# A change to a kernel

A Trainium2 kernel in raw Bass. Each change is traced through the code before it is run; then its result is given, and at the end why.

## The inputs

From the reference program:

~~~python
D_MODEL = 1024
BATCH = 1
SEQ = 512
DEPTH = 1
DEC_BATCH = 8
DEC_SEQ = 1
PAST_LEN = 4096
PAGE_SIZE = 128
A_GROUPS = 4
A_GROUP_W = 128
A_WIDTH = A_GROUPS * A_GROUP_W
CHUNK = 128
B_HEADS = 8
B_HEAD_DIM = 64
B_WIDTH = B_HEADS * B_HEAD_DIM
MOBA_BLOCK = 256
MOBA_TOPK = 3
Q_CHUNK = 8
MIX_WIDTH = A_WIDTH + B_WIDTH
IN_WIDTH = 3 * A_WIDTH + 4 * B_WIDTH
SPLIT_AT = (A_WIDTH, 2 * A_WIDTH, 3 * A_WIDTH, 3 * A_WIDTH + B_WIDTH,
            3 * A_WIDTH + 2 * B_WIDTH, 3 * A_WIDTH + 3 * B_WIDTH)
EPS = 1e-6
NEG = -1e30
kernel_name = "hymba_sgu_moba_alibi_step"
_drawn_inputs = setup_inputs
def setup_inputs(seed: int = 0) -> dict:
    key = jax.random.key(seed)
    ks = jax.random.split(key, 16)
    n_pages = PAST_LEN // PAGE_SIZE
    n_used = DEC_BATCH * n_pages
    n_phys = (n_used * 5 + 3) // 4
    perm = jax.random.permutation(ks[0], n_phys)
    page_table = perm[:n_used].reshape(DEC_BATCH, n_pages).astype(jnp.int32)
    nrm = jax.random.normal
    return {
        "x_prompt": nrm(ks[1], (BATCH, SEQ, D_MODEL), jnp.float32),
        "x_sample": nrm(ks[2], (DEC_BATCH, DEC_SEQ, D_MODEL), jnp.float32),
        "cache_k": nrm(ks[3], (DEPTH, n_phys, PAGE_SIZE, B_HEADS, B_HEAD_DIM), jnp.float32),
        "cache_v": nrm(ks[4], (DEPTH, n_phys, PAGE_SIZE, B_HEADS, B_HEAD_DIM), jnp.float32),
        "page_table": page_table,
        "g_pre": 1.0 + 0.05 * nrm(ks[5], (DEPTH, D_MODEL), jnp.float32),
        "w_in": nrm(ks[6], (DEPTH, D_MODEL, IN_WIDTH), jnp.float32) * D_MODEL ** -0.5,
        "sgu_gain": 1.0 + 0.05 * nrm(ks[7], (DEPTH, A_GROUPS, A_GROUP_W), jnp.float32),
        "sgu_w": nrm(ks[8], (DEPTH, A_GROUPS, CHUNK, CHUNK), jnp.float32) * CHUNK ** -0.5,
        "sgu_b": 1.0 + 0.1 * nrm(ks[9], (DEPTH, A_GROUPS, CHUNK), jnp.float32),
        "g_branch_a": 1.0 + 0.05 * nrm(ks[10], (DEPTH, A_WIDTH), jnp.float32),
        "g_branch_b": 1.0 + 0.05 * nrm(ks[11], (DEPTH, B_WIDTH), jnp.float32),
        "w_out": nrm(ks[12], (DEPTH, MIX_WIDTH, D_MODEL), jnp.float32) * MIX_WIDTH ** -0.5,
        "g_post": 1.0 + 0.05 * nrm(ks[13], (DEPTH, D_MODEL), jnp.float32),
    }
def setup_inputs(seed=0):
    import zlib
    import numpy as np
    out = dict(_drawn_inputs(seed))
    spreads = {}
    factors = {}
    for name, (base, spread) in spreads.items():
        noise = np.random.default_rng([zlib.crc32(name.encode()), seed]).standard_normal(out[name].shape)
        drawn = base * np.exp(spread * noise) if base else spread * noise
        out[name] = __import__('jax').numpy.asarray(drawn.astype(out[name].dtype))
    for name, factor in factors.items():
        out[name] = (out[name] * factor).astype(out[name].dtype)
    return out
~~~

## The kernel

This version passes the check below. Parts that the changes do not touch are left out, as marked.

~~~python
import concourse.bass as bass
import concourse.mybir as mybir
from contextlib import ExitStack
F32 = mybir.dt.float32
BF16 = mybir.dt.bfloat16
I32 = mybir.dt.int32
U32 = mybir.dt.uint32
ALU = mybir.AluOpType
ACT = mybir.ActivationFunctionType
AX = mybir.AxisListType
P = 128
D = 1024
KC = D // P
SEQ = 512
NT = SEQ // P
B = 8
H, HD = 8, 64
W = 512
G = 4
PAST = 4096
PAGE = 128
NPAGE = PAST // PAGE
BLK = 256
NB = PAST // BLK
TOP = 3
SQUARED = {"pj": ("va",), "sfd": ("va", "ga")}
ROWS = PAGE // 2
EPS = 1e-6
SCALE = HD ** -0.5
NEG = -1e30
RING = 2048
SLOPES = [2.0 ** -(h + 1) for h in range(H)]
CHUNKS = ["k", "q", "v", "u", "va", "ga", "gb"]
COL = {"u": 0, "va": 1, "ga": 2, "q": 3, "k": 4, "v": 5, "gb": 6}
SUMS = 6
PARTS = 4
def v_queue(b, k):
    if b < B - 1:
        return "POOL" if k == TOP - 1 else "SP"
    return ("SP", "POOL", "ACT")[k]
def make_plan():
    pairs = [(h, i) for h in range(H) for i in range(NT)]
    last = QUARTERS - 1
    lanes, spans, needs, rank = {}, {}, {}, {}
    def lane(eng, name, priority):
        lanes[eng, name] = []
        rank[eng, name] = priority
    def add(eng, name, s, lasts, *deps):
        lanes[eng, name].append(s)
        spans[eng, s] = lasts
        needs[eng, s] = deps
    for eng, names in (("PE", "gate score first attention side sample project"), ("ACT", "weight square score exp turn sample side evacuate squares fetch"),
                       ("DVE", "first " + DVE_LANES), ("POOL", POOL_LANES), ("SP", "spread rows fetch gather"),
                       ("Q", "weight key value")):
        for i, name in enumerate(names.split()):
            lane(eng, name, i)
    def project(s, lasts, *deps):
        add("PE", "project", s, lasts, *deps)
    def spj(c):
        weights = [("Q", ("w", c, WP - 1))] if c else [("Q", ("w0", x)) for x in range(QUARTERS)]
        add("PE", "sample", ("spj", c), 2.0, *weights, *([("ACT", ("sfd", c - 1))] if c else [("DVE", ("xs",))]))
        add("ACT", "sample", ("spj", c), 0.6, ("PE", ("spj", c)), *([("DVE", ("sfd", 4))] if c == 5 else []))
    def sfd(c):
# ... lines 64 to 78 left out
        if name == "va":
            add("SP", "rows", ("vns",), 0.5, ("DVE", ("sfd", c)))
    def kt(t):
        add("PE", "side", ("kt", t), 0.5, ("ACT", ("pj", 0, t)))
        add("ACT", "side", ("kt", t), 0.6, ("PE", ("kt", t)))
    def sg(t):
        add("PE", "side", ("sg", t), 1.05, ("DVE", ("pj", 4, t)))
        add("DVE", "groups", ("sg", t), 1.3, ("PE", ("sg", t)))
        add("ACT", "squares", ("sq", 0, t), 0.8, ("DVE", ("sg", t)))
        if t == NT - 1:
            add("POOL", "root", ("root", 0), 1.2, ("ACT", ("sq", 0, t)))
# ... lines 90 to 163 left out
    def turn_y(t):
        for half in range(2):
            project(("yt", t, half), 0.5, ("DVE", ("pj", 6, t)))
            add("DVE", "out", ("yt", t, half), 0.7, ("PE", ("yt", t, half)))
    def out(t, half):
        for x in range(QUARTERS):
            s = ("op", t, half) if x == last else ("op0", t, half, x)
            project(s, TILE_US / QUARTERS, *([("DVE", ("yt", t, 1)), ("Q", ("w", 7 + half, WP - 1))] if x == 0 else []))
        add("ACT", "evacuate", ("op", t, half), 0.8, ("PE", ("op", t, half)))
        add("DVE", "out", ("op", t, half), 0.8, ("ACT", ("op", t, half)), ("ACT", ("res",)))
        if half == 1:
            add("POOL", "root", ("op", t, 1), 1.0, ("DVE", ("op", t, 1)))
            add("DVE", "scale", ("opf", t), 1.3, ("POOL", ("op", t, 1)))
            add("SP", "rows", ("yrow", t), 0.5, ("DVE", ("opf", t)))
    for t in range(NT):
        turn_y(t)
        if t >= 1:
            out(t - 1, 0)
    out(NT - 1, 0)
    for t in range(NT):
        out(t, 1)
    for a in range(len(pairs) + 2):
        if a < len(pairs):
            h, i = pairs[a]
            s = ("qk", h, i)
            add("PE", "attention", s, 0.15 + 0.22 * (i + 1), ("ACT", ("kt", NT - 1)), ("DVE", ("pj", 1, NT - 1)),
                ("ACT", ("pj", 2, NT - 1)), ("DVE", ("wt",)))
            deps = [("PE", ("ptr",) + pairs[a - 2])] if a >= 2 else []
            add("DVE", "attention", s, 0.4 + 0.27 * (i + 1), ("PE", s), *deps)
            add("ACT", "exp", s, 0.5 + 0.11 * (i + 1), ("DVE", s))
        if 1 <= a <= len(pairs):
            h, i = pairs[a - 1]
            s = ("ptr", h, i)
            add("PE", "attention", s, 0.06 + 0.12 * (i + 1), ("ACT", ("qk", h, i)))
            deps = [("PE", ("pv",) + pairs[a - 3])] if a >= 3 else []
            add("ACT", "turn", s, 0.25 + 0.11 * (i + 1), ("PE", s), *deps)
        if a >= 2:
            h, i = pairs[a - 2]
            s = ("pv", h, i)
            deps = [("DVE", ("pv", h - 1, NT - 1))] if i == 0 and h >= 1 else []
            add("PE", "attention", s, 0.1 + 0.23 * (i + 1), ("ACT", ("ptr", h, i)), *deps)
            if i == NT - 1:
                add("DVE", "norm", s, 0.7, ("PE", s), *([("SP", ("krow", NT))] if h == 0 else []))
    add("ACT", "fetch", ("res",), 2.5, ("PE", ("pv", H - 1, NT - 1)), ("SP", ("vrow", NT)))
    for b in range(B):
        for n in range(NB):
            deps = [("DVE", ("ex", b - 1, PARTS - 1))] if b else []
            if n >= FLIGHT:
                deps.append(("Q", ("k", b, n - FLIGHT)))
            add("POOL", "load", ("ld", b, n), 1.25, *deps)
            add("Q", "key", ("k", b, n), KEY_US, ("POOL", ("ld", b, n)))
            deps = [("Q", ("k", b, n))]
# ... lines 216 to 269 left out
        before = [("ACT", ("ffd", half - 1))] if half else []
# ... lines 271 to 273 left out
        add("ACT", "score", ("ffd", half), 1.4, ("PE", ("ffd", half)))
    add("DVE", "tail", ("ffd", 0), 0.1, ("ACT", ("ffd", 1)))
    add("POOL", "tiny", ("ffd", 1), 1.0, ("DVE", ("ffd", 0)))
    add("DVE", "tail", ("ffd", 1), 1.5, ("POOL", ("ffd", 1)))
    banks = {"pa": [], "sb": [], "dc": []}
    def bank(s):
        kind = s[0]
        if kind in ("pj0", "op0") and s[3] == 0:
            return "pa", 2, (("DVE" if kind == "op0" or s[1] == 1 else "ACT"), (kind[:-1],) + s[1:3])
        if kind in ("xn", "xs", "rr", "wt", "kt", "sg", "qk", "ptr", "yt", "spj", "sfd", "fin2", "fop", "ffd"):
            freed = "DVE" if kind in ("xn", "xs", "wt", "sg", "qk", "yt", "fin2") else "ACT"
            return "sb", 3, (freed, ("fin2b",) if kind == "fin2" else s)
        if kind in ("bc", "mt", "mb", "pv0", "pv1", "sn", "fin0"):
            freed = {"pv0": "ACT", "pv1": "ACT"}.get(kind, "DVE")
            return "dc", 1, (freed, ("fin0b",) if kind == "fin0" else s)
        return None
    clock = dict(PLAN_START)
    ends, plan = {}, {eng: [] for eng, _ in lanes}
    for early, at in LANDED:
        ends["Q", early] = at
    heads = {x: 0 for x in lanes}
    table = "copy"
    reach = {"gate": MARGIN, "score": MARGIN, "spread": MARGIN}
    while True:
        best = None
        for x, line in lanes.items():
            if heads[x] == len(line):
                continue
            eng, s = x[0], line[heads[x]]
            deps = list(needs[eng, s])
            if eng == "PE" and bank(s):
                kind, size, _ = bank(s)
                if len(banks[kind]) >= size:
                    deps.append(banks[kind][-size])
            if any(d not in ends for d in deps):
                continue
            ready = max([ends[d] + (0.0 if d[0] == eng else LAG) for d in deps] + [0.0])
            hold = reach.get(x[1], 0.0) if eng == "PE" else 0.0
            if s[0] == "gs" and s[2] < G - 1:
                hold = EARLY_SUMS
            if eng == "POOL" and x[1] == "root" and s[0] != "op":
                hold = ROOT_HOLD
            start = max(clock[eng], ready + hold)
            key = (start if start > clock[eng] + SLACK else clock[eng], rank[x], start)
# ... lines 318 to 325 left out
            fn = {"qk": "exp", "fin0": "exp"}.get(s[0], table)
            if s[0] == "mb":
                fn = "exp"
            if s[0] in ("pj", "sfd"):
                fn = {"u": "gelu", "va": "gelu", "ga": "silu", "gb": "silu"}.get(CHUNKS[s[1]], table)
            lasts += 1.3 * (fn != table)
            table = fn
        if eng == "PE" and bank(s):
            banks[bank(s)[0]].append(bank(s)[2])
        clock[eng] = start + lasts
        ends[eng, s] = clock[eng] + {"Q": LANDS}.get(eng, 0.0)
        plan[eng].append(s)
        heads[x] += 1
    left = {x: line[heads[x]] for x, line in lanes.items() if heads[x] < len(line)}
    assert not left, left
    return plan
FLIGHT, WP, EARLY_SUMS, ROOT_HOLD, LANDS = 5, 4, 1.5, 3.0, 1.5
PLAN_START = {"PE": 3.6, "ACT": 2.8, "DVE": 1.0, "POOL": 6.3, "SP": 18.0, "Q": 12.0}
LANDED = [(("x", 0), 4.3), (("x", 1), 10.5), (("x", 2), 12.5), (("x", 3), 14.5), (("xs",), 5.5), (("w", 1, WP - 1), 31.0),
          (("w0", 0), 5.8), (("w0", 1), 7.2), (("w0", 2), 8.6), (("w0", 3), 10.0)]
TILE_US, KEY_US, LAG, MARGIN, SLACK, QUARTERS = 7.4, 1.65, 0.25, 1.2, 0.05, 4
DVE_LANES = "score gate attention groups norm out scale sample tail"
POOL_LANES = "root tiny load fetch"
def hymba_kernel(nc, x_prompt, x_sample, cache_k, cache_v, page_table, g_pre, w_in, sgu_gain, sgu_w,
                 sgu_b, g_branch_a, g_branch_b, w_out, g_post,
                 y_prompt, y_sample, k_prompt, v_prompt, k_sample, v_sample, sgu_v_sample):
    PLAN = make_plan()
    ORDER = PLAN
    pa_use, sb_use = {}, {}
    for s in ORDER["PE"]:
        if s[0] in ("pj0", "op0") and s[3] == 0:
            pa_use[(s[0][:-1],) + s[1:3]] = len(pa_use)
        if s[0] == "xn":
            sb_use[s + (0,)] = len(sb_use)
            sb_use[s + (1,)] = len(sb_use)
        if s[0] in ("xs", "rr", "spj", "sfd", "wt", "kt", "sg", "qk", "ptr", "yt", "fin2", "fop", "ffd"):
            sb_use[s] = len(sb_use)
    n_phys = cache_k.shape[1]
    k_rows = cache_k.rearrange("l g (p r) h d -> (l g p) (r h d)", r=2)
    v_pages = cache_v.rearrange("l g (p r) h d -> (l g) p r (h d)", r=2)
    x_rows = x_prompt.rearrange("b (t p) d -> (b t) p d", p=P)
    xs_rows = x_sample.rearrange("b t d -> (b t) d")
    y_rows = y_prompt.rearrange("b (t p) d -> (b t) p d", p=P)
    ys_rows = y_sample.rearrange("b t d -> (b t) d")
    kp_rows = k_prompt.rearrange("l b (t p) h d -> (l b t) p (h d)", p=P)
    vp_rows = v_prompt.rearrange("l b (t p) h d -> (l b t) p (h d)", p=P)
    ks_rows = k_sample.rearrange("l b t h d -> (l b t) (h d)")
# ... lines 373 to 376 left out
    q_rows = nc.dram_tensor("q_rows", [B, W], F32, kind="Internal").ap()
    ctx = ExitStack()
    with ctx:
        def sb(name, shape, dt=F32):
            return ctx.enter_context(nc.sbuf_tensor(name, shape, dt))
        def pb(name):
            return ctx.enter_context(nc.psum_tensor(name, [P, 512], F32))
        def sem(name):
            return ctx.enter_context(nc.semaphore(name))
        K = sb("K", [P, NB, 2, W])
        hT = sb("hT", [P, KC, SEQ])
        wbuf = sb("wbuf", [P, 2, KC, W])
        qT = sb("qT", [P, 4, SEQ])
        kT = sb("kT", [P, 4, SEQ])
        v = sb("v", [P, NT, W])
        yb = sb("yb", [P, NT, W])
        ya = sb("ya", [P, NT, W])
        vn = sb("vn", [P, 2, W])
        V = sb("V", [P, H * TOP, 2, HD])
# ... lines 396 to 403 left out
        pT = sb("pT", [P, 2, NT, P])
# ... lines 405 to 422 left out
        obs = sb("obs", [B, W])
        osb = sb("osb", [P, 2, 2 * HD])
        denr = sb("denr", [1, B, H])
        w00 = sb("w00", [B, G])
        b00 = sb("b00", [B, G])
        msum = sb("msum", [P, 48])
        rstd = sb("rstd", [P, 48])
        smax = sb("smax", [P, 2])
        ssum = sb("ssum", [P, H, NT])
        rinv = sb("rinv", [P, NT])
        kidx = sb("kidx", [P, B, NB], U32)
        poff = sb("poff", [P, 1])
        ptbf = sb("ptbf", [P, B, NB, 2])
        iota16 = sb("iota16", [H, NB])
        g16 = sb("g16", [H, G, 4])
        top8 = sb("top8", [H, 8])
        topi = sb("topi", [H, 8], U32)
        vals = sb("vals", [H, TOP, 3])
        oneh = sb("oneh", [H, TOP, NB])
# ... lines 442 to 450 left out
        MT = sb("MT", [H, B])
# ... lines 452 to 459 left out
        PA = [pb("PA0"), pb("PA1")]
        SB = [pb("SB0"), pb("SB1"), pb("SB2")]
        PO = pb("PO")
        DC = pb("DC")
        GB = pb("GB")
# ... lines 465 to 478 left out
        s_dve = sem("dve_done")
# ... lines 480 to 489 left out
        po_free = sem("po_free")
        s_ptused = sem("p_transposed_used")
# ... lines 492 to 495 left out
        s_pexp = sem("prompt_exp_ready")
# ... lines 497 to 528 left out
        def ones(rows, cols):
            return one[0:rows, :].broadcast_to([rows, cols])
# ... lines 531 to 541 left out
        WCH = len(CHUNKS) + 2
        krow_t = [yb[:, t, :] for t in range(NT)]
        def w_src(c):
            if c < len(CHUNKS):
                o = COL[CHUNKS[c]] * W
                return w_in_v[:, :, o:o + W]
            return w_out_v[:, :, (c - len(CHUNKS)) * W:(c - len(CHUNKS) + 1) * W]
        def w_wait(eng, c):
            if c == 0:
                for x in range(QUARTERS):
                    eng.wait_ge(s_w0[x], 16)
            elif c % 2 == 0:
                eng.wait_ge(s_w[0], 16 * WP * (c // 2))
            else:
                eng.wait_ge(s_w[1], 16 * WP * (c // 2 + 1))
        def load_w(eng, c, x):
            kcs = slice(x * KC // WP, (x + 1) * KC // WP)
            eng.dma_start(wbuf[:, c % 2, kcs, :], w_src(c)[:, kcs, :]).then_inc(s_w[c % 2], 16)
        def pa_full_wait(eng, step):
            n = pa_use[step]
            eng.wait_ge(pa_full[n % 2], n // 2 + 1)
        def pa_evac_wait(eng, step):
            n = pa_use[step]
            eng.wait_ge(pa_free[n % 2], n // 2 + 1)
        def pa_begin(eng, step):
            n = pa_use[step]
            if n >= 2:
                eng.wait_ge(pa_free[n % 2], n // 2)
            return PA[n % 2]
        def sb_full_wait(eng, step):
            n = sb_use[step]
            eng.wait_ge(sb_full[n % 3], n // 3 + 1)
        def sb_evac_wait(eng, step):
            n = sb_use[step]
            eng.wait_ge(sb_free[n % 3], n // 3 + 1)
        def sb_begin(eng, step):
            n = sb_use[step]
            if n >= 3:
                eng.wait_ge(sb_free[n % 3], n // 3)
            return SB[n % 3]
        def sb_bank(step):
            return SB[sb_use[step] % 3]
        def sb_filled(ins, step):
            ins.then_inc(sb_full[sb_use[step] % 3], 1)
        def sb_emptied(ins, step):
            ins.then_inc(sb_free[sb_use[step] % 3], 1)
        ms_no, rs_no, mso_no = {}, {}, {}
        for s in ORDER["ACT"]:
# ... lines 590 to 619 left out
        def sum_rows(eng, b, n):
            eng.wait_ge(s_k[n], 16 * (b + 1))
            if n < SUMS and b >= 1:
                eng.wait_ge(s_scr, b)
            if n in (4, 5) and b == 0:
                sb_full_wait(eng, ("xs",))
            if n >= SUMS:
                eng.wait_ge(s_gs, G * b + (n - SUMS) // 4 + 1)
            eng.tensor_tensor(ksum[:, n % SUMS, :], K[:, n, 0, :], K[:, n, 1, :], ALU.add).then_inc(s_dsum, 1)
        def wait_v(eng, b, hh):
            by_pool = sum(v_queue(x, k) == "POOL" for x in range(b + 1) for k in range(TOP))
            eng.wait_ge(s_v[hh], 16 * 4 * 2 * (TOP * (b + 1) - by_pool))
            if by_pool:
                eng.wait_ge(s_vp[hh], 16 * 4 * 2 * by_pool)
        def wait_v_free(eng, b, hh):
            if b >= 1:
                eng.wait_ge(dc_full, dc_use[(f"pv{hh}", b - 1)] + 1)
        @block.sync
        def _(sp):
            def load_x(t):
                sp.dma_start(x_tile[t], x_rows[t].rearrange("p (a b) -> p a b", a=2)).then_inc(s_xt[t], 16)
# ... lines 641 to 716 left out
        def _(pool):
            n_pool = [0]
            def link(ins):
                n_pool[0] += 1
                ins.then_inc(s_pool, 1)
                pool.wait_ge(s_pool, n_pool[0])
            pool.dma_start(ptb.rearrange("p b n j -> p (b n j)"),
                           page_table.rearrange("(a b) n -> a (b n)", a=1).broadcast_to([P, B * NPAGE])).then_inc(s_pt, 16)
            link(pool.memset(ident[:, :], 0.0))
            pool.affine_select(out=ident[:, :], in_=ident[:, :], compare_op=ALU.not_equal, fill=1.0,
# ... lines 727 to 737 left out
            def make_kidx():
                pool.wait_ge(s_pt, 16)
                link(pool.tensor_copy(ptbf[:, :, :, :], ptb))
                for j in range(2):
                    p0 = j * ROWS
                    link(pool.tensor_scalar(kidx[p0:p0 + ROWS, :, :], ptbf[p0:p0 + ROWS, :, :, j], float(ROWS),
                                            poff[p0:p0 + ROWS, 0:1], ALU.mult, ALU.add))
                link(pool.memset(one[:, :], 1.0))
                link(pool.memset(win[:, :], 0.0))
                link(pool.memset(win[:, 31:32], 1.0))
                link(pool.memset(g128[:, :], 0.0))
                pool.memset(selw[:, :], 0).then_inc(s_ones, 1)
            def load_k(m):
                b, n = divmod(m, NB)
                pool.indirect_dma_start(K[:, n, :, :].rearrange("p r w -> p (r w)"), None, k_rows,
                                        bass.IndirectOffsetOnAxis(ap=kidx[:, b, n:n + 1], axis=0)
                                        ).then_inc(s_k[n], 16)
            def make_rstd(s, rows, col, n=1):
                if s[0] == "op":
                    pool.wait_ge(s_mso, mso_no[s])
                elif s[0] == "ffd":
                    pool.wait_ge(s_mso, mso_no[("ffd", 0)])
                else:
                    pool.wait_ge(s_ms, ms_no[("sq", s[1], NT - 1) if s[0] == "root" else s])
                at = slice(col, col + n)
                link(pool.tensor_scalar_add(rstd[0:rows, at], msum[0:rows, at], EPS))
                pool.tensor_tensor(rstd[0:rows, at], rstd[0:rows, at], nhalf[0:rows, 0:n], ALU.pow).then_inc(s_rs, 1)
            def make_constants():
                link(pool.iota(alibi[:, :], [[1, SEQ]], base=-(SEQ - P), channel_multiplier=-1,
# ... lines 767 to 823 left out
        def _(pe):
            pe.wait_ge(s_ident, 1)
            def dc_begin(s):
                if dc_use[s] >= 1:
                    pe.wait_ge(dc_free, dc_use[s])
            def sample_partials(s, w, src):
                bank = sb_begin(pe, s)
                for kc in range(KC):
                    j = kc % 4
                    last = pe.matmul(bank[32 * j:32 * j + 32, :], src[:, kc, :], w[:, kc, :],
                                     start=(kc < 4), stop=(kc >= 4), tile_position=(0, 32 * j))
                sb_filled(last, s)
            for s in ORDER["PE"]:
# ... lines 837 to 859 left out
                elif kind in ("pj0", "pj"):
# ... lines 861 to 865 left out
                    if x == 0:
                        if t == 0 and c >= 1:
                            w_wait(pe, c)
                        if c == 0:
                            for half in range(2):
                                sb_evac_wait(pe, ("xn", t, half))
                        pa_begin(pe, ("pj", c, t))
                    for kc in range(x * KC // QUARTERS, (x + 1) * KC // QUARTERS):
# ... lines 874 to 880 left out
                elif kind == "spj":
                    c = s[1]
                    w_wait(pe, c)
                    if c == 0:
                        sb_evac_wait(pe, ("xs",))
                    sample_partials(s, wbuf[:, c % 2, :, :], hTs)
                elif kind in ("sfd", "ffd"):
                    if s == ("sfd", 0):
                        pe.wait_ge(s_fold, 1)
                    sb_evac_wait(pe, ("spj" if kind == "sfd" else "fop", s[1]))
                    bank = sb_begin(pe, s)
                    sb_filled(pe.matmul(bank[0:B, :], fold[:, :], spart[:, :], start=True, stop=True), s)
# ... lines 893 to 906 left out
                    sb_filled(last, s)
                elif kind == "sg":
                    t = s[1]
                    pe.wait_ge(s_vn, t + 1)
                    bank = sb_begin(pe, s)
                    for g in range(G):
                        last = pe.matmul(bank[:, g * P:(g + 1) * P], wsT[:, g, :],
                                         vn[:, t % 2, g * P:(g + 1) * P], start=True, stop=True)
                    sb_filled(last, s)
                elif kind == "qk":
                    h, i = s[1], s[2]
                    if (h, i) == (0, 0):
                        for t in range(NT):
                            pa_evac_wait(pe, ("pj", 1, t))
                            sb_evac_wait(pe, ("kt", t))
                    bank = sb_begin(pe, s)
                    o = 64 * (h % 2)
                    sb_filled(pe.matmul(bank[:, 0:(i + 1) * P], qT[o:o + HD, h // 2, i * P:(i + 1) * P],
                                        kT[o:o + HD, h // 2, 0:(i + 1) * P], start=True, stop=True,
                                        tile_position=(o, 0)), s)
                elif kind == "ptr":
                    h, i = s[1], s[2]
                    a = h * NT + i
                    pe.wait_ge(s_pexp, a + 1)
                    bank = sb_begin(pe, s)
                    for jt in range(i + 1):
                        last = pe.transpose(bank[:, jt * P:(jt + 1) * P], pr[:, a % 2, jt * P:(jt + 1) * P], ident[:, :])
                    sb_filled(last, s)
                elif kind == "pv":
                    h, i = s[1], s[2]
                    a = h * NT + i
                    sb_evac_wait(pe, ("ptr", h, i))
                    if a == 0:
                        for t in range(NT):
                            pa_evac_wait(pe, ("pj", 2, t))
                    if i == 0 and h >= 1:
                        pe.wait_ge(po_free, h)
                    for jt in range(i + 1):
                        last = pe.matmul(PO[:, i * HD:(i + 1) * HD], pT[:, a % 2, jt, :],
                                         v[:, jt, h * HD:(h + 1) * HD], start=(jt == 0), stop=(jt == i))
                    last.then_inc(s_ptused, 1)
                elif kind == "yt":
                    t, half = s[1], s[2]
                    pe.wait_ge(s_ydone, NT + t + 1)
                    bank = sb_begin(pe, s)
                    src = (ya if half == 0 else yb)
                    for i in range(4):
                        last = pe.transpose(bank[:, i * P:(i + 1) * P], src[:, t, i * P:(i + 1) * P], ident[:, :])
                    sb_filled(last, s)
                elif kind in ("op0", "op"):
# ... lines 957 to 960 left out
                    if x == 0:
                        if t == 0:
                            w_wait(pe, c)
                        for hf in range(2):
                            sb_evac_wait(pe, ("yt", t, hf))
                        pa_begin(pe, ("op", t, half))
                    for kc in range(x * KC // QUARTERS, (x + 1) * KC // QUARTERS):
# ... lines 968 to 987 left out
                elif kind == "bc":
                    dc_begin(s)
                    pe.wait_ge(s_spr, s[1] + 1)
                    pe.matmul(DC[:, 0:H * TOP], ones(H, P), spread[:, :, :].rearrange("p a b -> p (a b)"),
                              start=True, stop=True).then_inc(dc_full, 1)
                elif kind == "mt":
                    dc_begin(s)
                    pe.wait_ge(s_mxr, s[1] + 1)
                    pe.transpose(DC[0:H, 0:P], mx[:, :], ident[:, :]).then_inc(dc_full, 1)
                elif kind == "mb":
                    dc_begin(s)
                    pe.wait_ge(s_dgm, s[1] + 1)
                    pe.matmul(DC[:, 0:H], ones(H, P), dgm[:, :], start=True, stop=True).then_inc(dc_full, 1)
                elif kind in ("pv0", "pv1"):
                    b, hh = s[1], int(kind[2])
# ... lines 1003 to 1028 left out
                elif kind == "fop":
                    c = len(CHUNKS) + s[1]
                    w_wait(pe, c)
                    sb_evac_wait(pe, ("fin2",))
                    sample_partials(s, wbuf[:, c % 2, :, :], hTs)
        @block.scalar
        def _(act):
            act.dma_start(gpre[:, :], g_pre.rearrange("l (k p) -> p (l k)", p=P),
                          allow_slow_non_contiguous=True).then_inc(s_gpre, 16)
            act.dma_start(xs_sb, xs_rows).then_inc(s_xs, 16)
            n_act = [0]
            def link(ins):
                n_act[0] += 1
                ins.then_inc(s_act, 1)
                act.wait_ge(s_act, n_act[0])
            squared = []
            wide_junk = pT[:, 0, :, :].rearrange("p a q -> p (a q)").bitcast(BF16)
            def mean_square(src, rows, col, width, n, done, at=0):
                if squared and at == 0:
                    act.wait_ge(*squared[-1])
                squared.append((done, n))
                out = wide_junk if src.shape[-1] > W else junk
                return act.activation(out[0:rows, at:at + src.shape[-1]], src, ACT.Square,
                                      scale=float(width) ** -0.5, accum_out=msum[0:rows, col:col + 1])
            n_ms, n_sq = [0], [0]
            def mean_squares(src, rows, col, width):
                n_ms[0] += 1
                mean_square(src, rows, col, width, n_ms[0], s_ms).then_inc(s_ms, 1)
            def group_squares(src, rows, col):
                n_ms[0] += 1
                for g in range(G):
                    last = mean_square(src[:, g * P:(g + 1) * P], rows, col + g, P, n_ms[0], s_ms, at=g * P)
                last.then_inc(s_ms, 1)
            def half_square(src, rows, col):
                n_sq[0] += 1
                mean_square(src, rows, col, D, n_sq[0], s_sq).then_inc(s_sq, 1)
            for s in ORDER["ACT"]:
# ... lines 1066 to 1071 left out
                if kind == "res":
                    act.wait_ge(s_ptused, H * NT)
                    act.wait_ge(s_vrow_stored, 16 * (NT + 1))
                    for t in range(NT):
                        act.dma_start(xres[t], x_rows[t].rearrange("p (a b) -> p a b", a=2)).then_inc(s_xres, 16)
                    act.dma_start(gpost, g_post.broadcast_to([P, D])).then_inc(s_xres, 16)
                if kind == "xn":
                    t = s[1]
# ... lines 1080 to 1084 left out
                elif kind == "rr":
                    sb_full_wait(act, s)
                    sb_emptied(act.copy(rrow, sb_bank(s)[:, :]), s)
                elif kind == "pj":
# ... lines 1089 to 1091 left out
                    if name == "va" and t >= 2:
                        sb_full_wait(act, ("sg", t - 2))
                    if name == "ga" and t < 2:
                        sb_full_wait(act, ("sg", NT - 2 + t))
                    if name in ("ga", "gb") and (name, t) not in (("ga", 0), ("ga", 1)):
                        act.wait_ge(s_ydone, (c - 5) * NT + t - 1)
                    if name == "k":
                        act.wait_ge(s_rs, rs_no[("xn", t)])
                    pa_full_wait(act, s)
                    bank = PA[n % 2][:, :]
                    dst, fn, sc_ = {"k": (yb[:, t, :], ACT.Copy, rstd[:, t:t + 1]),
# ... lines 1103 to 1105 left out
                                    "gb": (vn[:, t % 2, :], ACT.Silu, rstd[:, t:t + 1])}[name]
                    act.activation(dst, bank, fn, scale=sc_).then_inc(pa_free[n % 2], 1)
                    if name == "va":
                        act.wait_ge(pa_free[n % 2], n // 2 + 1)
                        group_squares(vn[:, t % 2, :], P, 8 + 4 * t)
                elif kind == "sq":
                    t = s[2]
                    if s[1] == 0:
                        sb_evac_wait(act, ("sg", t))
                        mean_squares(ya[:, t, :], P, 24 + t, W)
                    else:
                        act.wait_ge(po_free, H)
                        mean_squares(yb[:, t, :], P, 28 + t, W)
                elif kind == "sfd":
                    c = s[1]
                    name = CHUNKS[c]
                    if c == 0:
                        act.wait_ge(s_rs, rs_no[("xs",)])
                    sb_full_wait(act, s)
                    if name == "ga":
                        act.wait_ge(s_vns_stored, 16)
# ... lines 1127 to 1132 left out
                                    "ga": (vns, ACT.Silu, rstd[0:B, 4:5]), "gb": (ks, ACT.Silu, rstd[0:B, 4:5])}[name]
                    sb_emptied(act.activation(dst[:, :], sb_bank(s)[0:B, :], fn, scale=sc_), s)
                    if name == "va":
                        sb_evac_wait(act, s)
                        group_squares(vns[:, :], B, 32)
                    if name == "ga":
                        mean_squares(yas[:, :], B, 36, W)
                elif kind == "qk":
                    h, i = s[1], s[2]
                    a = h * NT + i
                    act.wait_ge(s_pmax, a + 1)
                    act.activation(pr[:, a % 2, 0:(i + 1) * P], pr[:, a % 2, 0:(i + 1) * P], ACT.Exp,
                                   bias=smax[:, a % 2:a % 2 + 1], accum_out=ssum[:, h, i:i + 1]).then_inc(s_pexp, 1)
                elif kind == "ptr":
                    h, i = s[1], s[2]
                    a = h * NT + i
                    sb_full_wait(act, s)
                    if a >= 2:
                        act.wait_ge(s_ptused, a - 1)
                    sb_emptied(act.copy(pT[:, a % 2, 0:i + 1, :],
                                        sb_bank(s)[:, 0:(i + 1) * P].rearrange("p (j q) -> p j q", q=P)), s)
                elif kind == "fetch":
                    b, hh, k = s[1:]
                    act.wait_ge(s_sel, b + 1)
                    wait_v_free(act, b, hh)
# ... lines 1158 to 1166 left out
                elif kind in ("spj", "fop"):
                    c = s[1] if kind == "spj" else len(CHUNKS) + s[1]
                    sb_full_wait(act, s)
                    if kind == "spj" and CHUNKS[c] == "ga":
                        act.wait_ge(s_yas, 1)
                    sb_emptied(act.copy(spart[:, :], sb_bank(s)[:, :]), s)
                elif kind == "kt":
                    t = s[1]
                    sb_full_wait(act, s)
                    sb_emptied(act.copy(kT[:, :, t * P:(t + 1) * P],
                                        sb_bank(s)[:, :].rearrange("p (f q) -> p f q", f=4)), s)
                elif kind in ("pv0", "pv1"):
# ... lines 1179 to 1182 left out
                    if hh == 1:
                        act.copy(denr[0:1, b, :], DC[0:1, 2 * HD:2 * HD + H])
                    act.copy(osb[:, b % 2, hh * HD:(hh + 1) * HD], DC[:, hh * HD:(hh + 1) * HD]).then_inc(dc_free, 1)
                elif kind == "fin0":
                    act.wait_ge(s_fin0, 1)
# ... lines 1188 to 1191 left out
                elif kind == "ffd":
                    half = s[1]
                    sb_full_wait(act, s)
                    dst = (yas if half == 0 else obs)
                    sb_emptied(act.copy(dst[:, :], sb_bank(s)[0:B, :]), s)
# ... lines 1197 to 1199 left out
        def _(dve):
            n_dve = [0]
            def link(ins):
                n_dve[0] += 1
                ins.then_inc(s_dve, 1)
                dve.wait_ge(s_dve, n_dve[0])
            def rstd_wait(s):
                dve.wait_ge(s_rs, rs_no[s])
            for s in ORDER["DVE"]:
                kind = s[0]
                if kind == "wt":
                    dve.wait_ge(s_const, 1)
                    dve.wait_ge(s_small, 16 * 6)
                    sb_full_wait(dve, s)
                    sb_emptied(dve.tensor_copy(wsT[:, :, :], sb_bank(s)[:, :].rearrange("p (g t) -> p g t", g=G)), s)
                elif kind == "xn":
                    t = s[1]
                    for half in range(2):
                        at = s + (half,)
                        sb_full_wait(dve, at)
                        if t == 0 and half == 0:
                            dve.wait_ge(s_gpre, 16)
# ... lines 1222 to 1225 left out
                elif kind == "xs":
                    dve.wait_ge(s_fold, 1)
                    dve.wait_ge(s_gpre, 16)
                    sb_full_wait(dve, s)
                    sb_emptied(dve.tensor_tensor(hTs[:, :, 0:B], sb_bank(s)[:, 0:KC * B].rearrange("p (k b) -> p k b", k=KC),
                                                 gpre[:, :].unsqueeze(2).broadcast_to([P, KC, B]), ALU.mult), s)
                elif kind == "rr":
                    rstd_wait(("xn", NT - 1))
                    dve.wait_ge(s_ident, 1)
                    for t in range(NT):
# ... lines 1236 to 1238 left out
                elif kind == "pj":
                    c, t = s[1], s[2]
                    name = CHUNKS[c]
                    if name == "q":
                        sb_evac_wait(dve, ("rr",))
                        pa_full_wait(dve, s)
                        n = pa_use[s]
# ... lines 1246 to 1286 left out
                elif kind == "sg":
                    t = s[1]
                    sb_full_wait(dve, s)
                    for g in range(G):
                        last = dve.scalar_tensor_tensor(
                            out=ya[:, t, g * P:(g + 1) * P], in0=sb_bank(s)[:, g * P:(g + 1) * P],
                            scalar=sgub[:, g:g + 1], in1=ya[:, t, g * P:(g + 1) * P], op0=ALU.add, op1=ALU.mult)
                    sb_emptied(last, s)
                elif kind == "qk":
                    h, i = s[1], s[2]
                    a = h * NT + i
                    if a >= 2:
                        sb_full_wait(dve, ("ptr",) + divmod(a - 2, NT))
                    sb_full_wait(dve, s)
                    m = (i + 1) * P
                    sb_emptied(dve.scalar_tensor_tensor(out=pr[:, a % 2, 0:m], in0=alibi[:, SEQ - m:SEQ], scalar=SLOPES[h],
                                                        in1=sb_bank(s)[:, 0:m], op0=ALU.mult, op1=ALU.add), s)
                    sb_evac_wait(dve, s)
                    dve.tensor_reduce(smax[:, a % 2:a % 2 + 1], pr[:, a % 2, 0:m], AX.X, ALU.max,
                                      negate=True).then_inc(s_pmax, 1)
                elif kind == "pv":
                    h = s[1]
                    if h == 0:
                        dve.wait_ge(s_krow_stored, 16 * (NT + 1))
                    dve.wait_ge(s_ptused, NT * (h + 1))
                    dve.wait_ge(s_pexp, NT * (h + 1))
                    link(dve.reciprocal(rinv[:, :], ssum[:, h, :]))
                    dve.tensor_tensor(yb[:, :, h * HD:(h + 1) * HD], PO[:, 0:NT * HD].rearrange("p (t d) -> p t d", t=NT),
                                      rinv[:, :].unsqueeze(2).broadcast_to([P, NT, HD]), ALU.mult).then_inc(po_free, 1)
                elif kind == "yt":
                    t, half = s[1], s[2]
                    sb_full_wait(dve, s)
                    sb_emptied(dve.tensor_tensor(hT[:, 4 * half:4 * half + 4, t * P:(t + 1) * P],
                                                 sb_bank(s)[:, :].rearrange("p (k q) -> p k q", k=4),
                                                 gab[:, 4 * half:4 * half + 4].unsqueeze(2).broadcast_to([P, 4, P]),
                                                 ALU.mult), s)
                elif kind == "op":
                    t, half = s[1], s[2]
# ... lines 1325 to 1465 left out
                elif kind == "fin2b":
                    at = ("fin2",)
                    sb_full_wait(dve, at)
                    sb_emptied(dve.tensor_tensor(hTs[:, :, 0:B], sb_bank(at)[:, 0:KC * B].rearrange("p (k b) -> p k b", k=KC),
                                                 gab[:, :].unsqueeze(2).broadcast_to([P, KC, B]), ALU.mult), at)
                elif kind == "ffd" and s[1] == 0:
                    dve.wait_ge(s_sq, sq_use[("ffd", 1)] + 1)
                    dve.tensor_tensor(msum[0:B, 39:40], msum[0:B, 38:39], msum[0:B, 39:40], ALU.add).then_inc(s_mso, 1)
                elif kind == "ffd":
# ... lines 1475 to 1484 left out
_INS = ['x_prompt', 'x_sample', 'cache_k', 'cache_v', 'page_table', 'g_pre', 'w_in', 'sgu_gain', 'sgu_w',
        'sgu_b', 'g_branch_a', 'g_branch_b', 'w_out', 'g_post']
_OUTS = [(1, SEQ, D), (B, 1, D), (1, 1, SEQ, H, HD), (1, 1, SEQ, H, HD), (1, B, 1, H, HD), (1, B, 1, H, HD),
         (1, B, 1, W)]
def kernel(**inputs):
# ... lines 1490 to 1495 left out
    for name in _INS:
        a = _np.ascontiguousarray(inputs[name])
        arrays[f"in_{name}"] = a
        args.append(nc.dram_tensor(f"in_{name}", a.shape, _mybir.dt.from_np(a.dtype), kind="ExternalInput").ap())
    for i, shape in enumerate(_OUTS):
        args.append(nc.dram_tensor(f"out_{i}", shape, F32, kind="ExternalOutput").ap())
# ... lines 1502 to 1505 left out
~~~

## The check

Each version is built for the chip and then run in the instruction-level simulator with its race detector on. The run must end, and the outputs must be finite and agree with the reference within bounds. A version can fail by a data race, a semaphore race, a deadlock, NaN or inf, wrong values, a read of memory that it has not written, or a refusal by the build. The simulator fills memory that was never written with NaN and refuses most reads of bytes that still belong to an earlier tile. The race detector takes semaphore waits and drains, with what follows from them, as order. Queue order serves between TensorE's matmuls and transposes, except in the row-tile case below; on another engine it does not order a compute instruction's write after an earlier compute instruction's read, whatever the distance. It also counts as data races, when nothing orders them, two engines on one PSUM bank and 32-partition quadrant, reads included; two matmuls from different row tiles of one tiling mode into one bank and quadrant; and two Pool instructions in which different Q7 cores both read or both write the same 16 partitions, the cores being counted from each operand's start partition. A wait on an engine's compute instruction covers its earlier compute instructions. Most reads of SBUF or PSUM bytes last written under another tensor's name are refused, padding included.

## Change 1, to the kernel above

~~~diff
--- before.py
+++ after.py
@@ -34,12 +34,12 @@
 COL = {"u": 0, "va": 1, "ga": 2, "q": 3, "k": 4, "v": 5, "gb": 6}
 SUMS = 6
 PARTS = 4
+ATT = [(2 * p + e, i) for p in range(H // 2) for i in range(NT) for e in range(2)]
 def v_queue(b, k):
     if b < B - 1:
         return "POOL" if k == TOP - 1 else "SP"
     return ("SP", "POOL", "ACT")[k]
 def make_plan():
-    pairs = [(h, i) for h in range(H) for i in range(NT)]
     last = QUARTERS - 1
     lanes, spans, needs, rank = {}, {}, {}, {}
     def lane(eng, name, priority):
@@ -182,28 +182,32 @@
     out(NT - 1, 0)
     for t in range(NT):
         out(t, 1)
-    for a in range(len(pairs) + 2):
-        if a < len(pairs):
-            h, i = pairs[a]
-            s = ("qk", h, i)
-            add("PE", "attention", s, 0.15 + 0.22 * (i + 1), ("ACT", ("kt", NT - 1)), ("DVE", ("pj", 1, NT - 1)),
+    for u in range(len(ATT) // 2 + 1):
+        if u < len(ATT) // 2:
+            i = ATT[2 * u][1]
+            both = ("qq",) + ATT[2 * u]
+            add("PE", "attention", both, 0.2 + 0.22 * (i + 1), ("ACT", ("kt", NT - 1)), ("DVE", ("pj", 1, NT - 1)),
                 ("ACT", ("pj", 2, NT - 1)), ("DVE", ("wt",)))
-            deps = [("PE", ("ptr",) + pairs[a - 2])] if a >= 2 else []
-            add("DVE", "attention", s, 0.4 + 0.27 * (i + 1), ("PE", s), *deps)
-            add("ACT", "exp", s, 0.5 + 0.11 * (i + 1), ("DVE", s))
-        if 1 <= a <= len(pairs):
-            h, i = pairs[a - 1]
-            s = ("ptr", h, i)
-            add("PE", "attention", s, 0.06 + 0.12 * (i + 1), ("ACT", ("qk", h, i)))
-            deps = [("PE", ("pv",) + pairs[a - 3])] if a >= 3 else []
-            add("ACT", "turn", s, 0.25 + 0.11 * (i + 1), ("PE", s), *deps)
-        if a >= 2:
-            h, i = pairs[a - 2]
-            s = ("pv", h, i)
-            deps = [("DVE", ("pv", h - 1, NT - 1))] if i == 0 and h >= 1 else []
-            add("PE", "attention", s, 0.1 + 0.23 * (i + 1), ("ACT", ("ptr", h, i)), *deps)
-            if i == NT - 1:
-                add("DVE", "norm", s, 0.7, ("PE", s), *([("SP", ("krow", NT))] if h == 0 else []))
+            for a in (2 * u, 2 * u + 1):
+                s = ("qk",) + ATT[a]
+                deps = [("PE", ("ptr",) + ATT[a - 2])] if a >= 2 else []
+                add("DVE", "attention", s, 0.4 + 0.27 * (i + 1), ("PE", both), *deps)
+                add("ACT", "exp", s, 0.5 + 0.11 * (i + 1), ("DVE", s))
+        if u >= 1:
+            for a in (2 * u - 2, 2 * u - 1):
+                h, i = ATT[a]
+                s = ("pv", h, i)
+                deps = [("DVE", ("pv", h - 2, NT - 1))] if i == 0 and h >= 2 else []
+                add("PE", "attention", s, 0.1 + 0.23 * (i + 1), ("ACT", ("ptr", h, i)), *deps)
+                if i == NT - 1:
+                    add("DVE", "norm", s, 0.7, ("PE", s), *([("SP", ("krow", NT))] if h == 0 else []))
+        if u < len(ATT) // 2:
+            for a in (2 * u, 2 * u + 1):
+                h, i = ATT[a]
+                s = ("ptr", h, i)
+                add("PE", "attention", s, 0.06 + 0.12 * (i + 1), ("ACT", ("qk", h, i)))
+                deps = [("PE", ("pv",) + ATT[a - 2])] if a >= 2 else []
+                add("ACT", "turn", s, 0.25 + 0.11 * (i + 1), ("PE", s), *deps)
     add("ACT", "fetch", ("res",), 2.5, ("PE", ("pv", H - 1, NT - 1)), ("SP", ("vrow", NT)))
     for b in range(B):
         for n in range(NB):
@@ -280,7 +284,9 @@
         kind = s[0]
         if kind in ("pj0", "op0") and s[3] == 0:
             return "pa", 2, (("DVE" if kind == "op0" or s[1] == 1 else "ACT"), (kind[:-1],) + s[1:3])
-        if kind in ("xn", "xs", "rr", "wt", "kt", "sg", "qk", "ptr", "yt", "spj", "sfd", "fin2", "fop", "ffd"):
+        if kind == "qq":
+            return "sb", 3, ("DVE", ("qk",) + s[1:])
+        if kind in ("xn", "xs", "rr", "wt", "kt", "sg", "ptr", "yt", "spj", "sfd", "fin2", "fop", "ffd"):
             freed = "DVE" if kind in ("xn", "xs", "wt", "sg", "qk", "yt", "fin2") else "ACT"
             return "sb", 3, (freed, ("fin2b",) if kind == "fin2" else s)
         if kind in ("bc", "mt", "mb", "pv0", "pv1", "sn", "fin0"):
@@ -305,6 +311,8 @@
                 kind, size, _ = bank(s)
                 if len(banks[kind]) >= size:
                     deps.append(banks[kind][-size])
+                    if s[0] == "qq":
+                        deps.append(banks[kind][1 - size])
             if any(d not in ends for d in deps):
                 continue
             ready = max([ends[d] + (0.0 if d[0] == eng else LAG) for d in deps] + [0.0])
@@ -332,6 +340,8 @@
             table = fn
         if eng == "PE" and bank(s):
             banks[bank(s)[0]].append(bank(s)[2])
+            if s[0] == "qq":
+                banks["sb"].append(("DVE", ("qk", s[1] + 1, s[2])))
         clock[eng] = start + lasts
         ends[eng, s] = clock[eng] + {"Q": LANDS}.get(eng, 0.0)
         plan[eng].append(s)
@@ -344,7 +354,7 @@
 LANDED = [(("x", 0), 4.3), (("x", 1), 10.5), (("x", 2), 12.5), (("x", 3), 14.5), (("xs",), 5.5), (("w", 1, WP - 1), 31.0),
           (("w0", 0), 5.8), (("w0", 1), 7.2), (("w0", 2), 8.6), (("w0", 3), 10.0)]
 TILE_US, KEY_US, LAG, MARGIN, SLACK, QUARTERS = 7.4, 1.65, 0.25, 1.2, 0.05, 4
-DVE_LANES = "score gate attention groups norm out scale sample tail"
+DVE_LANES = "score attention gate groups norm out scale sample tail"
 POOL_LANES = "root tiny load fetch"
 def hymba_kernel(nc, x_prompt, x_sample, cache_k, cache_v, page_table, g_pre, w_in, sgu_gain, sgu_w,
                  sgu_b, g_branch_a, g_branch_b, w_out, g_post,
@@ -358,8 +368,11 @@
         if s[0] == "xn":
             sb_use[s + (0,)] = len(sb_use)
             sb_use[s + (1,)] = len(sb_use)
-        if s[0] in ("xs", "rr", "spj", "sfd", "wt", "kt", "sg", "qk", "ptr", "yt", "fin2", "fop", "ffd"):
+        if s[0] in ("xs", "rr", "spj", "sfd", "wt", "kt", "sg", "ptr", "yt", "fin2", "fop", "ffd"):
             sb_use[s] = len(sb_use)
+        if s[0] == "qq":
+            for e in range(2):
+                sb_use[("qk", s[1] + e, s[2])] = len(sb_use)
     n_phys = cache_k.shape[1]
     k_rows = cache_k.rearrange("l g (p r) h d -> (l g p) (r h d)", r=2)
     v_pages = cache_v.rearrange("l g (p r) h d -> (l g) p r (h d)", r=2)
@@ -913,20 +926,22 @@
                         last = pe.matmul(bank[:, g * P:(g + 1) * P], wsT[:, g, :],
                                          vn[:, t % 2, g * P:(g + 1) * P], start=True, stop=True)
                     sb_filled(last, s)
-                elif kind == "qk":
+                elif kind == "qq":
                     h, i = s[1], s[2]
                     if (h, i) == (0, 0):
                         for t in range(NT):
                             pa_evac_wait(pe, ("pj", 1, t))
                             sb_evac_wait(pe, ("kt", t))
-                    bank = sb_begin(pe, s)
-                    o = 64 * (h % 2)
-                    sb_filled(pe.matmul(bank[:, 0:(i + 1) * P], qT[o:o + HD, h // 2, i * P:(i + 1) * P],
-                                        kT[o:o + HD, h // 2, 0:(i + 1) * P], start=True, stop=True,
-                                        tile_position=(o, 0)), s)
+                    heads = [("qk", h + e, i) for e in range(2)]
+                    both = [sb_begin(pe, at) for at in heads]
+                    for e, at in enumerate(heads):
+                        o = HD * e
+                        sb_filled(pe.matmul(both[e][:, 0:(i + 1) * P], qT[o:o + HD, h // 2, i * P:(i + 1) * P],
+                                            kT[o:o + HD, h // 2, 0:(i + 1) * P], start=True, stop=True,
+                                            tile_position=(o, 0)), at)
                 elif kind == "ptr":
                     h, i = s[1], s[2]
-                    a = h * NT + i
+                    a = ATT.index((h, i))
                     pe.wait_ge(s_pexp, a + 1)
                     bank = sb_begin(pe, s)
                     for jt in range(i + 1):
@@ -934,15 +949,16 @@
                     sb_filled(last, s)
                 elif kind == "pv":
                     h, i = s[1], s[2]
-                    a = h * NT + i
+                    a = ATT.index((h, i))
                     sb_evac_wait(pe, ("ptr", h, i))
                     if a == 0:
                         for t in range(NT):
                             pa_evac_wait(pe, ("pj", 2, t))
-                    if i == 0 and h >= 1:
-                        pe.wait_ge(po_free, h)
+                    if i == 0 and h >= 2:
+                        pe.wait_ge(po_free, h - 1)
+                    o = NT * HD * (h % 2)
                     for jt in range(i + 1):
-                        last = pe.matmul(PO[:, i * HD:(i + 1) * HD], pT[:, a % 2, jt, :],
+                        last = pe.matmul(PO[:, o + i * HD:o + (i + 1) * HD], pT[:, a % 2, jt, :],
                                          v[:, jt, h * HD:(h + 1) * HD], start=(jt == 0), stop=(jt == i))
                     last.then_inc(s_ptused, 1)
                 elif kind == "yt":
@@ -1139,13 +1155,13 @@
                         mean_squares(yas[:, :], B, 36, W)
                 elif kind == "qk":
                     h, i = s[1], s[2]
-                    a = h * NT + i
+                    a = ATT.index((h, i))
                     act.wait_ge(s_pmax, a + 1)
                     act.activation(pr[:, a % 2, 0:(i + 1) * P], pr[:, a % 2, 0:(i + 1) * P], ACT.Exp,
                                    bias=smax[:, a % 2:a % 2 + 1], accum_out=ssum[:, h, i:i + 1]).then_inc(s_pexp, 1)
                 elif kind == "ptr":
                     h, i = s[1], s[2]
-                    a = h * NT + i
+                    a = ATT.index((h, i))
                     sb_full_wait(act, s)
                     if a >= 2:
                         act.wait_ge(s_ptused, a - 1)
@@ -1294,9 +1310,9 @@
                     sb_emptied(last, s)
                 elif kind == "qk":
                     h, i = s[1], s[2]
-                    a = h * NT + i
+                    a = ATT.index((h, i))
                     if a >= 2:
-                        sb_full_wait(dve, ("ptr",) + divmod(a - 2, NT))
+                        sb_full_wait(dve, ("ptr",) + ATT[a - 2])
                     sb_full_wait(dve, s)
                     m = (i + 1) * P
                     sb_emptied(dve.scalar_tensor_tensor(out=pr[:, a % 2, 0:m], in0=alibi[:, SEQ - m:SEQ], scalar=SLOPES[h],
@@ -1308,10 +1324,11 @@
                     h = s[1]
                     if h == 0:
                         dve.wait_ge(s_krow_stored, 16 * (NT + 1))
-                    dve.wait_ge(s_ptused, NT * (h + 1))
-                    dve.wait_ge(s_pexp, NT * (h + 1))
+                    dve.wait_ge(s_ptused, ATT.index((h, NT - 1)) + 1)
+                    dve.wait_ge(s_pexp, ATT.index((h, NT - 1)) + 1)
+                    o = NT * HD * (h % 2)
                     link(dve.reciprocal(rinv[:, :], ssum[:, h, :]))
-                    dve.tensor_tensor(yb[:, :, h * HD:(h + 1) * HD], PO[:, 0:NT * HD].rearrange("p (t d) -> p t d", t=NT),
+                    dve.tensor_tensor(yb[:, :, h * HD:(h + 1) * HD], PO[:, o:o + NT * HD].rearrange("p (t d) -> p t d", t=NT),
                                       rinv[:, :].unsqueeze(2).broadcast_to([P, NT, HD]), ALU.mult).then_inc(po_free, 1)
                 elif kind == "yt":
                     t, half = s[1], s[2]
~~~

### Trace

1. The hunks in order.
 - `ATT` is added and the local `pairs` is removed. For each head pair, `ATT` runs i = 0..3 with both heads at each i: (0,0),(1,0),(0,1),(1,1),…,(0,3),(1,3),(2,0),…,(7,3).
 - The attention lanes of `make_plan` are rebuilt around a PE step `qq`, with new deps for `qk`, `ptr` and `pv`.
 - `bank` maps `qq` to "sb". Two added hunks check a second ring entry and append a second one.
 - `DVE_LANES` moves `attention` ahead of `gate`.
 - `sb_use` gives each `qq` two ring numbers under `qk` names.
 - The PE `qq` step issues two matmuls on row tiles 0 and 64 into two SB banks.
 - PE `ptr`, ACT `qk`/`ptr` and DVE `qk` take `a` from `ATT.index`; `a % 2` indexes `pr`, `pT` and `smax`.
 - PE `pv` writes `PO` at `o = NT * HD * (h % 2)` and waits `po_free >= h - 1` from h = 2.
 - DVE `pv` waits by `ATT.index` and reads `PO[:, o:o + NT * HD]`.

2. Ring numbering and plan: is `qq` safe in three SB banks? Consecutive numbers n and n+1 give different n % 3, so the two heads land in different banks. `sb_begin` waits `sb_free[n % 3] >= n // 3` for each. The plan adds `banks[kind][-3]` and `banks[kind][-2]`, which are the owners of those two slots, and then appends `("DVE", ("qk", h, i))` and `("DVE", ("qk", h + 1, i))`. The two entries per `qq` agree with `sb_use`, which is numbered in the same PE order. This closes at `banks["sb"].append(("DVE", ("qk", s[1] + 1, s[2])))`.

3. Row tiles: could the two matmuls meet in one bank? `tile_position=(o, 0)` with o = 0 and 64 differs, and the banks differ by step 2. The operands `qT[o:o + HD, ...]` and `kT[o:o + HD, ...]` start at partition o, which fits the row tile. A later matmul into the same bank waits for its evacuation through `sb_begin`. For i = 3 the output is 512 fp32, exactly one bank. No fault here.

4. `pr`, `smax` and `pT` by `a % 2`. First trips: a = 0 is (0,0), a = 1 is (1,0), a = 2 is (0,1). DVE `qk` at a = 2 waits `("ptr",) + ATT[0]` full, so the transpose has read `pr[:, 0]`; that transpose had waited `s_pexp >= 1`, so exp has read `smax[:, 0]`. At a = 8, (2,0), the wait is on ptr (0,3). At a = 31, (7,3), it is on ptr (7,2). ACT `ptr` at a waits `s_ptused >= a - 1`, so pv of a - 2 is finished; pv is issued in `ATT` order. These close at `sb_full_wait(dve, ("ptr",) + ATT[a - 2])` and `act.wait_ge(s_ptused, a - 1)`.

5. Is there a cycle of waits? The PE lane order is qq(u), pv(2u-2), pv(2u-1), ptr(2u), ptr(2u+1). ptr(2u) needs the exps, which need qq(u); pv(2u-2) needs ptr(2u-2) evacuated, one trip earlier. ACT `turn` at a needs pv(a-2), placed before ptr(a). `pv` (2,0) needs norm 0, which needs pv (0,3) at a = 6. pv (3,0) needs norm 1, after a = 7. The printed attention deps match these waits, and each points to an earlier item. No cycle appears in them.

6. `PO` halves. Head 0 uses columns 0..255, head 1 columns 256..511, all of one 2 KiB bank and all 128 partitions. Accumulation: each `pv` step opens with `start=(jt == 0)` and finishes with `stop=(jt == i)` before the next step begins, so clearing the bank's bits loses no open group; finished data stays.

7. Does DVE read `PO` while PE writes it? Norm 0 waits `s_ptused >= ATT.index((0, 3)) + 1` = 7 and `s_pexp >= 7`. The seventh increment is from pv (0,3). The next `pv` is (1,3), a = 7, writing `PO[:, 448:512]`. Its waits are `sb_evac_wait(pe, ("ptr", 1, 3))` and nothing on `po_free`, since i = 3. So norm 0, reading columns 0..255, and pv (1,3) touch the same bank in all four quadrants. Disjoint columns do not help: the Trainium skill's PSUM page says collisions go by bank and quadrant, even at disjoint columns.

8. Could another wait order them? Order would need either PE to wait for norm 0 before a = 7, or DVE to have seen a = 7 done before norm 0. The first is absent: the first `po_free` wait afterwards is pv (2,0), a = 8. The second could come only from DVE queue position, for example if norm 0 stood after `qk` a = 10, which waits ptr a = 8, issued after pv a = 7. The plan makes norm 0 ready when pv a = 6 ends. `qk` a = 10 becomes ready only after a = 7 and ptr 8, and the planner takes the earlier start, so norm 0 is not ordinarily behind it.

9. The last pair has less shelter. Norm 6 waits `s_ptused >= ATT.index((6, 3)) + 1` = 31. pv (7,3), a = 31, follows with no wait on DVE's norm, and no later `qk` exists to carry a PE wait into DVE. An unrelated step between could do it if it waited on PE work issued after a = 31.

10. The other side: norm 1 waits `s_ptused >= 8`, while pv (2,0) at a = 8 waits only `po_free >= 1`, which is norm 0. It writes `PO[:, 0:64]` while norm 1 may read columns 256..511. The same pattern recurs for norms 3 and 5. The old code had `pe.wait_ge(po_free, h)`, which kept the bank to one head and held off every write during a read.

11. `rinv` has a related gap. Norm 1's `reciprocal` rewrites the `rinv` that norm 0's `tensor_tensor` reads, both on DVE. Formerly norm h+1 followed `po_free` through PE and `s_ptused`. Now `s_ptused >= 8` comes from a pv that never waited for norm 0. A `qk` between would order it through `sb_evac_wait(dve, s)`, but for heads 6 and 7 no `qk` remains. This is a second possible data race.

12. Remaining counts: `s_ptused` and `s_pexp` still total 32, and `po_free` totals 8, which suits `act.wait_ge(s_ptused, H * NT)` and `act.wait_ge(po_free, H)`. `ssum[:, h, i:i+1]` is complete at the indexed `s_pexp`. These close.

13. Ranking: the unordered DVE read and PE write in bank `PO` arise at every head pair, first at norm 0 against pv (1,3), so escaping would need a chance DVE order at all four pairs and on both sides. The `rinv` rewrite ranks second. The forecast is a data race, reported as a PSUM bank conflict on `PO`.

Verdict before the run: it fails with a data race (chance of passing: 4 in 100).

### Result

The version failed with a data race.

~~~text
PsumBankConflict: PSUM bank conflict (core 0): DVE READ(PO) and the earlier PE WRITE(PO) both use PSUM bank 5, partitions 0-31, and nothing orders them: the earlier instruction is PE instruction #449 and engine DVE is only synchronized with PE instructions through #441.
Prior Instruction I-4859 :  PE Matmult out=[dt.float32@PO_set+448:[[512, 128], [1, 64]]] in=[dt.float32@v_set+1600:[[2048, 128], [1, 64]], dt.float32@pT_set+896:[[1024, 128], [1, 128]]] start_tensor_calc=False stop_tensor_calc=True tile_size=(128, 128) tile_position=(0, 0)  update:S[p_transposed_used]++1
Current Instruction I-7814 : DVE TensorTensor wait:S[dve_done]>=45 out=[dt.float32@yb_set:[[2048, 128], [512, 4], [1, 64]]] in=[dt.float32@PO_set:[[512, 128], [1, 256]], dt.float32@rinv_set:[[4, 128], [1, 4], [0, 64]]] op=AluOpType.mult  update:S[po_free]++1
~~~

## Trying a fix

Step 7 found it: PE #449 writes `PO` from element 448, pv (1,3), while norm 0 reads columns 0..255 and DVE knows PE only through #441. Steps 10 and 11 name the same slip at the next pair and in `rinv`; all are mended, with matching planner dependencies.

~~~diff
--- before.py
+++ after.py
@@ -198,8 +198,8 @@
                 h, i = ATT[a]
                 s = ("pv", h, i)
-                deps = [("DVE", ("pv", h - 2, NT - 1))] if i == 0 and h >= 2 else []
+                deps = [("DVE", ("pv", h - 1 - h % 2, NT - 1))] if i == 0 and h >= 2 else []
                 add("PE", "attention", s, 0.1 + 0.23 * (i + 1), ("ACT", ("ptr", h, i)), *deps)
                 if i == NT - 1:
-                    add("DVE", "norm", s, 0.7, ("PE", s), *([("SP", ("krow", NT))] if h == 0 else []))
+                    add("DVE", "norm", s, 0.7, ("PE", ("pv", h - h % 2 + 1, NT - 1)), *([("SP", ("krow", NT))] if h == 0 else []))
         if u < len(ATT) // 2:
             for a in (2 * u, 2 * u + 1):
@@ -956,5 +956,5 @@
                             pa_evac_wait(pe, ("pj", 2, t))
                     if i == 0 and h >= 2:
-                        pe.wait_ge(po_free, h - 1)
+                        pe.wait_ge(po_free, h - h % 2)
                     o = NT * HD * (h % 2)
                     for jt in range(i + 1):
@@ -1325,5 +1325,7 @@
                     if h == 0:
                         dve.wait_ge(s_krow_stored, 16 * (NT + 1))
-                    dve.wait_ge(s_ptused, ATT.index((h, NT - 1)) + 1)
+                    if h >= 1:
+                        dve.wait_ge(po_free, h)
+                    dve.wait_ge(s_ptused, ATT.index((h - h % 2 + 1, NT - 1)) + 1)
                     dve.wait_ge(s_pexp, ATT.index((h, NT - 1)) + 1)
                     o = NT * HD * (h % 2)
~~~

Both norms of a pair now wait for `s_ptused` at 8, 16, 24 or 32, and the next pair's first pv waits for both norms, so `PO` is never read during a write. `po_free >= h` orders each `rinv` rewrite. The planner carries the cross-engine waits, so a deadlock is unlikely. The risk is another race, in left-out lines or from the moved `attention` lane, that the first report hid. Chance of passing: 83 in 100.

The patched version passed the check.

The run confirms that the patched version builds, ends and passes; it was not run on a chip. The patch cures the fault. It gives up starting an even head's norm before pv (h + 1, 3), and the next pair's first pv before an odd head's norm. For odd h, `dve.wait_ge(po_free, h)` orders the `rinv` rewrite without relying on some other DVE wait falling between the two norms; for even h the pair's waits already order `rinv`. No run tested a hunk alone.

## Why change 1 failed

The deciding rule is bank and quadrant rather than address. The Trainium skill's PSUM page states it: TensorE writes colliding with VectorE reads raised an error on trn2, disjoint columns included. In the passing kernel one head owned the bank, and `pe.wait_ge(po_free, h)` held the next head's first pv back. A chip is exposed whenever the two overlap in time.

The trace in hindsight. The forecast was right. Step 7 decided it, naming norm 0 against pv (1,3). Step 8 left out norm 0's other plan dep, `("SP", ("krow", NT))`, and rested on the planner's usual choice rather than a traced schedule; the message settles that norm 0 was not ordered behind pv (1,3).

The run stopped at its first fault, so it neither confirmed nor ruled out the collisions of step 10 and the `rinv` race of step 11. The patched version orders both: pv (2,0) waits for `po_free` at 2, and each norm from head 1 on waits for the one before it.

To carry over. When a change puts a second producer's output into other columns of a PSUM bank, check that every access to it is ordered with all accesses that another engine makes to the same bank and quadrant, not only with those to the same columns.
